# A change to a kernel

A Trainium2 kernel in raw Bass for eight cores. Each change is traced through the code before it is run; then its result is given, and at the end why.

## The reference

~~~python
import jax, jax.numpy as jnp
from jax import lax
import numpy as np
D_MODEL = 4096
BATCH = 4
SEQ = 4096
DEPTH = 1
MEM_LEN = 256
MIX_WIDTH = D_MODEL
GROUP_DIM = 128
CONV_WIDTH = MIX_WIDTH // 2
SCONV_WIDTH = MIX_WIDTH - CONV_WIDTH
N_CONV_GROUPS = CONV_WIDTH // GROUP_DIM
N_SCONV_HEADS = SCONV_WIDTH // GROUP_DIM
IN_WIDTH = 2 * CONV_WIDTH + 3 * SCONV_WIDTH
CONV_KERNEL = 31
SHORT_KERNEL = 3
FFN_KERNEL = 3
D_FF = ((8 * D_MODEL // 3 + 255) // 256) * 256
N_XATTN_HEADS = 4
XATTN_HEAD_DIM = D_MODEL // N_XATTN_HEADS
EPS = 1e-6
kernel_name = "hybrid_conformer_shortconv_xattn_convffn"
def rms_norm(x, g):
    xf = x.astype(jnp.float32)
    y = xf * lax.rsqrt(jnp.mean(xf * xf, axis=-1, keepdims=True) + EPS)
    return (y * g.astype(jnp.float32)).astype(x.dtype)
def group_layer_norm(x, g, b, group):
    shape = x.shape
    xf = x.astype(jnp.float32).reshape(*shape[:-1], shape[-1] // group, group)
    mu = jnp.mean(xf, axis=-1, keepdims=True)
    xc = xf - mu
    var = jnp.mean(xc * xc, axis=-1, keepdims=True)
    y = (xc * lax.rsqrt(var + EPS)).reshape(shape)
    return (y * g.astype(jnp.float32) + b.astype(jnp.float32)).astype(x.dtype)
def causal_dwconv(x, w):
    K = w.shape[0]
    T = x.shape[1]
    xp = jnp.pad(x, ((0, 0), (K - 1, 0), (0, 0)))
    y = xp[:, 0:T, :] * w[0]
    for k in range(1, K):
        y = y + xp[:, k:k + T, :] * w[k]
    return y
def setup_inputs(seed: int = 0) -> dict:
    key = jax.random.key(seed)
    ks = jax.random.split(key, 24)
    def nrm(k, shape, scale):
        return jax.random.normal(k, shape, jnp.float32) * scale
    def gain(k, shape):
        return 1.0 + 0.02 * jax.random.normal(k, shape, jnp.float32)
    L = DEPTH
    return {
        "x": nrm(ks[0], (BATCH, SEQ, D_MODEL), 1.0),
        "mem": nrm(ks[1], (BATCH, MEM_LEN, D_MODEL), 1.0),
        "g_mix": gain(ks[2], (L, D_MODEL)),
        "w_in": nrm(ks[3], (L, D_MODEL, IN_WIDTH), D_MODEL ** -0.5),
        "conv_a_w": nrm(ks[4], (L, CONV_KERNEL, CONV_WIDTH), CONV_KERNEL ** -0.5),
        "conv_a_b": nrm(ks[5], (L, CONV_WIDTH), 0.02),
        "ln_a_g": gain(ks[6], (L, CONV_WIDTH)),
        "ln_a_b": nrm(ks[7], (L, CONV_WIDTH), 0.02),
        "conv_b_w": nrm(ks[8], (L, SHORT_KERNEL, SCONV_WIDTH), SHORT_KERNEL ** -0.5),
        "w_out": nrm(ks[9], (L, MIX_WIDTH, D_MODEL), MIX_WIDTH ** -0.5),
        "g_xattn": gain(ks[10], (L, D_MODEL)),
        "g_mem": gain(ks[11], (D_MODEL,)),
        "w_q": nrm(ks[12], (L, D_MODEL, D_MODEL), D_MODEL ** -0.5),
        "w_k": nrm(ks[13], (L, D_MODEL, D_MODEL), D_MODEL ** -0.5),
        "w_v": nrm(ks[14], (L, D_MODEL, D_MODEL), D_MODEL ** -0.5),
        "w_o": nrm(ks[15], (L, D_MODEL, D_MODEL), D_MODEL ** -0.5),
        "g_ffn": gain(ks[16], (L, D_MODEL)),
        "w_gate": nrm(ks[17], (L, D_MODEL, D_FF), D_MODEL ** -0.5),
        "w_up": nrm(ks[18], (L, D_MODEL, D_FF), D_MODEL ** -0.5),
        "conv_f_w": nrm(ks[19], (L, FFN_KERNEL, D_FF), FFN_KERNEL ** -0.5),
        "w_down": nrm(ks[20], (L, D_FF, D_MODEL), D_FF ** -0.5),
        "g_final": gain(ks[21], (D_MODEL,)),
    }
def reference(x, mem, g_mix, w_in, conv_a_w, conv_a_b, ln_a_g, ln_a_b, conv_b_w,
              w_out, g_xattn, g_mem, w_q, w_k, w_v, w_o, g_ffn, w_gate, w_up,
              conv_f_w, w_down, g_final):
    B, T, D = x.shape
    M = mem.shape[1]
    memn = rms_norm(mem, g_mem)
    splits = [CONV_WIDTH, 2 * CONV_WIDTH, 2 * CONV_WIDTH + SCONV_WIDTH,
              2 * CONV_WIDTH + 2 * SCONV_WIDTH]
    h = x
    for l in range(DEPTH):
        xn = rms_norm(h, g_mix[l])
        proj = xn @ w_in[l]
        a_val, a_gate, b_gate, c_gate, b_h = jnp.split(proj, splits, axis=-1)
        u = a_val * jax.nn.sigmoid(a_gate)
        u = causal_dwconv(u, conv_a_w[l]) + conv_a_b[l]
        u = jax.nn.silu(group_layer_norm(u, ln_a_g[l], ln_a_b[l], GROUP_DIM))
        v = b_gate * causal_dwconv(c_gate * b_h, conv_b_w[l])
        mix = jnp.concatenate([u, v], axis=-1)
        h = h + mix @ w_out[l]
        xn = rms_norm(h, g_xattn[l])
        q = (xn @ w_q[l]).reshape(B, T, N_XATTN_HEADS, XATTN_HEAD_DIM)
        k = (memn @ w_k[l]).reshape(B, M, N_XATTN_HEADS, XATTN_HEAD_DIM)
        vm = (memn @ w_v[l]).reshape(B, M, N_XATTN_HEADS, XATTN_HEAD_DIM)
        s = jnp.einsum('bthd,bmhd->bhtm', q.astype(jnp.float32), k.astype(jnp.float32))
        p = jax.nn.softmax(s * (XATTN_HEAD_DIM ** -0.5), axis=-1).astype(vm.dtype)
        o = jnp.einsum('bhtm,bmhd->bthd', p, vm).reshape(B, T, D)
        h = h + o @ w_o[l]
        xn = rms_norm(h, g_ffn[l])
        g = causal_dwconv(xn @ w_gate[l], conv_f_w[l])
        f = jax.nn.silu(g) * (xn @ w_up[l])
        h = h + f @ w_down[l]
    return rms_norm(h, g_final)
~~~

## The kernel

This version passes the check below. Parts that the changes do not touch are left out, as marked.

~~~python
import numpy as np
from collections import deque
from contextlib import ExitStack
import concourse.bass as bass
import concourse.mybir as mybir
from concourse.bass_utils import run_bass_kernel_spmd
F32 = mybir.dt.float32
BF16 = mybir.dt.bfloat16
ALU = mybir.AluOpType
AF = mybir.ActivationFunctionType
AX = mybir.AxisListType
D = 4096
SEQ = 4096
TOK_CORE = 2048
HALO = 32
HT = 1024
MEM = 256
INW = 10240
DFF = 11008
FC = 86
EPS = 1e-6
NW = 6
AW = 1058
NSLOT = 130
DP = [(0, 16), (16, 16), (32, 12), (44, 16), (60, 16), (76, 10)]
P_GMIX, P_GX, P_GF, P_GFIN, P_GMEM = 0, 32, 64, 96, 128
P_CAW = 160
P_CAB = P_CAW + 16 * 31
P_LNG = P_CAB + 16
P_LNB = P_LNG + 16
P_CBW = P_LNB + 16
P_CFW = P_CBW + 48
P_MASK = P_CFW + FC * 3
P_EPS = P_MASK + 1
NPAR = P_EPS + 1
class T:
    __slots__ = ("name", "w", "r", "dsem", "dcount")
    def __init__(self, name):
        self.name = name
        self.w = None
        self.r = {}
        self.dsem = None
        self.dcount = 0
class Eng:
    def __init__(self, name):
        self.name = name
        self.count = 0
        self.ops = []
        self.waited = {}
class Prog:
    def __init__(self):
        self.engs = {n: Eng(n) for n in ("pe", "act", "dve", "pool", "sp")}
        self.dsems = []
    def _deps(self, eng, reads, writes):
        need = {}
        def add(ev):
            if ev is None:
                return
            sk, v = ev
            if sk == "pe" and eng.name == "pe":
                return
            if eng.waited.get(sk, 0) < v and need.get(sk, 0) < v:
                need[sk] = v
        for t in reads:
# ... lines 65 to 72 left out
    def op(self, en, fn, reads=(), writes=()):
# ... lines 74 to 76 left out
        ev = (en, eng.count)
        eng.ops.append(("op", fn, waits, None))
        for t in reads:
            if t.r.get(ev[0], 0) < ev[1]:
# ... lines 81 to 85 left out
    def dma(self, en, out, in_, semT, reads=(), writes=()):
        eng = self.engs[en]
        waits = self._deps(eng, reads, writes)
        if semT.dsem is None:
            semT.dsem = "d%d" % len(self.dsems)
            self.dsems.append(semT.dsem)
        semT.dcount += 1
        ev = (semT.dsem, 16 * semT.dcount)
        def fn(e):
            i = e.dma_start(out=out, in_=in_)
            return i, i
        eng.ops.append(("dma", fn, waits, semT.dsem))
        for t in reads:
            if t.r.get(ev[0], 0) < ev[1]:
                t.r[ev[0]] = ev[1]
        for t in writes:
            t.w = ev
            t.r = {}
        return ev
    def wait_all(self, en, tiles):
        eng = self.engs[en]
        waits = self._deps(eng, [], tiles)
        eng.ops.append(("wait", None, waits, None))
    def emit(self, nc, es):
        sems = {}
        for n in list(self.engs) + self.dsems:
            sems[n] = es.enter_context(nc.semaphore("s_" + n))
        block = es.enter_context(nc.Block())
        hw = {"pe": block.tensor, "act": block.scalar, "dve": block.vector,
              "pool": block.gpsimd, "sp": block.sync}
        def make(en):
            eng = self.engs[en]
            def body(e):
                for kind, fn, waits, sig in eng.ops:
                    if kind == "wait":
                        for sk, v in waits:
                            e.wait_ge(sems[sk], v)
                        continue
                    if kind == "dma" or len(waits) == 0:
                        for sk, v in waits:
                            e.wait_ge(sems[sk], v)
# ... lines 127 to 140 left out
class BG:
    def __init__(self):
        self.q = deque()
    def add(self, cost, fn):
        self.q.append((cost, fn))
    def run(self, budget):
        while self.q and budget > 0:
            cost, fn = self.q.popleft()
            fn()
            budget -= cost
    def drain(self):
        self.run(1e9)
def build():
    nc = bass.Bass("TRN2", target_bir_lowering=False)
    def din(name, shp):
        return nc.dram_tensor(name, shp, F32, kind="ExternalInput").ap()
    xin = din("xin", [32, 128, HALO + TOK_CORE])
    memin = din("memin", [16, 128, 2 * MEM])
    par_d = din("params", [128, NPAR])
    id_d = din("ident", [128, 128])
    w_in = din("w_in", [80, 128, 4096])
    w_out = din("w_out", [32, 128, 4096])
    w_qt = din("w_q", [4, 16, 128, 2048])
    w_k = din("w_k", [32, 128, 4096])
    w_v = din("w_v", [32, 128, 4096])
    w_o = din("w_o", [4, 16, 128, 2048])
    w_gate = din("w_gate", [FC, 128, 4096])
    w_up = din("w_up", [FC, 128, 4096])
    w_down = din("w_down", [32, 128, FC * 128])
    out_f = nc.dram_tensor("out", [2, 32 * 128 * HT], F32, kind="ExternalOutput").ap()
    out0 = out_f[0].rearrange("(c p t) -> c p t", c=32, p=128)
    out1 = out_f[1].rearrange("(b p t) -> b p t", b=2, p=128)
    def scrd(name, shp, dt):
        return nc.dram_tensor(name, shp, dt, kind="Internal").ap()
    h0_scr = scrd("h0_scr", [32, 128, 64 + HT], F32)
    h1_scr = scrd("h1_scr", [2, 128, 32 * 512], F32)
    hx_scr = scrd("hx_scr", [32, 128, HT], BF16)
    mix_scr = scrd("mix_scr", [32, 128, 2 + TOK_CORE], BF16)
    f0_scr = scrd("f0_scr", [128, FC * HT], BF16)
    f1_scr = scrd("f1_scr", [2, 128, FC * 512], BF16)
    kt_scr = scrd("kt_scr", [4, 128, 8 * MEM], BF16)
    vt_scr = scrd("vt_scr", [4, 128, 8 * MEM], BF16)
    g_scr = scrd("g_scr", [2, 128, 64 * MEM], BF16)
    vw_scr = scrd("vw_scr", [32, 128, 8 * 128], BF16)
    pg = Prog()
    es = ExitStack()
    es.enter_context(nc.allow_low_precision("bf16 matmul operands with fp32 PSUM accumulation"))
    def sb(name, shape, dt):
        return es.enter_context(nc.sbuf_tensor(name, shape, dt))
    NR0 = 32 * (HALO + HT)
    NR1 = 32 * (HT + 2)
    RR = sb("RR", [128, NR0 + NR1], BF16)
    R = [RR[:, 0:NR0].rearrange("p (c t) -> p c t", c=32), RR[:, NR0:NR0 + NR1].rearrange("p (c t) -> p c t", c=32)]
    wsl = [sb("wsl%d" % i, [128, 2048], BF16) for i in range(NW)]
    par = sb("par", [128, NPAR], F32)
    identB = sb("identB", [128, 128], BF16)
    onesB = sb("onesB", [128, 128], BF16)
    onesF = sb("onesF", [128, 128], F32)
    xs0 = sb("st0", [128, HALO + HT], F32)
    st = [xs0[:, 0:HT + 2], sb("st1", [128, HT], F32)[:, :]]
    hst = [sb("hst%d" % i, [128, HT + 2], F32) for i in range(2)]
    uhist = sb("uhist", [128, 16, 30], F32)
    cbhist = sb("cbhist", [128, 16, 2], F32)
    ghist = sb("ghist", [128, FC, 2], F32)
    misc = sb("misc", [128, 2 * HT + 4], BF16)
    arena = sb("arena", [128, 4, AW], F32)
    yc = sb("yc", [128, HT + 2], F32)
    a3f = sb("a3f", [128, 2304], BF16)
    sm = sb("sm", [128, 36], F32)
    ps = es.enter_context(nc.psum_tensor("ps", [128, 8, 512], F32))
    RT = [[T("R%d_%d" % (i, c)) for c in range(32)] for i in range(2)]
    RgT = [[T("Rg%d_%d" % (i, c)) for c in range(8)] for i in range(2)]
    wT = [T("w%d" % i) for i in range(NW)]
    parT, constT = T("par"), T("const")
    stT = [T("st0"), T("st1")]
    hstT = [T("hst0"), T("hst1")]
    uhT = [T("uh%d" % j) for j in range(16)]
    cbhT = [T("cbh%d" % j) for j in range(16)]
    ghT = [T("gh%d" % j) for j in range(FC)]
    kvoT = [T("kvo0"), T("kvo1")]
    arT = [T("ar%d" % i) for i in range(4)]
    ycT = T("yc")
    sqT, mixoT = T("sq"), T("mixo")
    smT = T("sm")
    bkT = [T("bk%d" % i) for i in range(8)]
    hD = [[T("hD%d_%d" % (i, c)) for c in range(32)] for i in range(2)]
    mixD = [[T("mixD%d_%d" % (i, c)) for c in range(32)] for i in range(2)]
    fD = [[T("fD%d_%d" % (i, c)) for c in range(FC)] for i in range(2)]
    ktD = [T("ktD%d" % i) for i in range(32)]
    vtD = [T("vtD%d" % i) for i in range(32)]
    gD = [[T("gD%d_%d" % (i, j)) for j in range(16)] for i in range(4)]
    vwD = [[T("vwD%d_%d" % (i, h)) for h in range(4)] for i in range(16)]
    u_, y_, cb_, sg_ = [arena[:, i, :] for i in range(4)]
    uT, yT, cbT, sgT = arT
    kvo = [misc[:, 0:512], misc[:, 512:1024]]
    sq_ = a3f[:, 0:1056]
    mixo = a3f[:, 1152:2208]
    psf = ps[:, :, :].rearrange("p a b -> p (a b)")
    IN = [(3, 352, 0), (2, 512, 0)]
    ST = [(3, 342, 30), (2, 512, 0)]
    MN = [(2, 512, 32), (2, 512, 0)]
    NST = [HT + 2, HT]
    HB = [0, HT + 2]
    def hap(H, oc):
        if H == 0:
            return h0_scr[oc][:, 62:64 + HT]
        return h1_scr[:, :, oc * 512:(oc + 1) * 512].rearrange("b p t -> p b t")
    def h2(ap, H):
        return ap if H == 0 else ap.rearrange("p (b t) -> p b t", b=2)
    def acc(H):
        if H == 0:
            i = nxt("acc0", 2)
            return [3 * i, 3 * i + 1, 3 * i + 2]
        i = nxt("acc1", 3)
        return [2 * i, 2 * i + 1]
    def av(bk, nb, n):
        return ps[:, bk[0]:bk[0] + nb, 0:n]
    def bT(bk):
        return [bkT[b] for b in bk]
    def v(ap, nb):
        return ap.rearrange("p (b n) -> p b n", b=nb)
    def pc(col):
        return par[:, col:col + 1]
    cnt = {"w": 0, "acc0": 0, "acc1": 0, "kv": 0, "ring": 0, "aux": 0, "tb": 0}
    def nxt(key, n):
        i = cnt.get(key, 0) % n
        cnt[key] = i + 1
        return i
    def act(out, in_, func, reads, writes, **kw):
        def fn(e):
            i = e.activation(out=out, in_=in_, func=func, **kw)
            return i, i
        pg.op("act", fn, reads=reads, writes=writes)
    def tt(out, in0, in1, op, reads, writes):
        def fn(e):
            i = e.tensor_tensor(out=out, in0=in0, in1=in1, op=op)
            return i, i
        pg.op("dve", fn, reads=reads, writes=writes)
    def stt(out, in0, scalar, in1, op0, op1, reads, writes):
        def fn(e):
            i = e.scalar_tensor_tensor(out=out, in0=in0, scalar=scalar, in1=in1, op0=op0, op1=op1)
            return i, i
        pg.op("dve", fn, reads=reads, writes=writes)
    def ts(out, in0, s1, s2, op0, op1, reads, writes):
        def fn(e):
            if s2 is None:
                i = e.tensor_scalar(out=out, in0=in0, scalar1=s1, scalar2=None, op0=op0)
            else:
                i = e.tensor_scalar(out=out, in0=in0, scalar1=s1, scalar2=s2, op0=op0, op1=op1)
            return i, i
        pg.op("dve", fn, reads=reads, writes=writes)
    def recip(out, in_, reads, writes):
        def fn(e):
            i = e.reciprocal(out=out, in_=in_)
            return i, i
        pg.op("dve", fn, reads=reads, writes=writes)
    def mms(lst, reads, writes):
        def fn(e):
            first = last = None
            for (out, lhsT, rhs, s, t) in lst:
                last = e.matmul(out, lhsT=lhsT, rhs=rhs, start=s, stop=t)
                if first is None:
                    first = last
            return first, last
        pg.op("pe", fn, reads=reads, writes=writes)
    def trs(lst, reads, writes):
        def fn(e):
            first = last = None
            for (out, in_, idn) in lst:
                last = e.transpose(out, in_, idn)
                if first is None:
                    first = last
            return first, last
        pg.op("pe", fn, reads=reads, writes=writes)
    def wload(src, n):
        si = nxt("w", NW)
        pg.dma("pool", wsl[si][:, 0:n], src, wT[si], reads=(), writes=(wT[si],))
        return si
    def wload_bf(src, n, dT):
        si = nxt("w", NW)
        pg.dma("pool", wsl[si][:, 0:n], src, wT[si], reads=dT, writes=(wT[si],))
        return si
    def chunk(wd, oc, H, r, geo, k0, nk, bk=None):
        nb, n, base = geo
        bk = acc(H) if bk is None else bk
# ... lines 326 to 339 left out
    def ring(name):
        lst = ring_lists[name]
        for _ in lst:
            rec = lst[nxt("ring_" + name, len(lst))]
            if rec[2].name not in busy:
                busy.add(rec[2].name)
                return rec
        raise RuntimeError("no free buffer")
    def free(rec):
        busy.discard(rec[2].name)
# ... lines 350 to 361 left out
    def f_init(e):
        e.memset(onesB[:, :], 1.0 / 128.0)
        e.memset(cb_[:, 0:32], 0.0)
        i = e.memset(onesF[:, :], 1.0 / 128.0)
        return i, i
    pg.op("dve", f_init, writes=[constT, cbT])
    def rstd_from(psap, psT, dst, dT):
        act(dst, psap, AF.Sqrt, psT + [parT], [dT], bias=pc(P_EPS), scale=1.0 / 32.0)
        recip(dst, dst, [], [dT])
    def inherit(dst, srcs):
        for t in srcs:
            evs = list(t.r.items()) + ([t.w] if t.w is not None else [])
            for sk, val in evs:
                if dst.r.get(sk, 0) < val:
                    dst.r[sk] = val
# ... lines 377 to 414 left out
    def memf(c):
        return R[1][:, c // 2, (c % 2) * 512:(c % 2 + 1) * 512].bitcast(F32)
    def memn(c):
        return R[1][:, 16 + c // 4, (c % 4) * MEM:(c % 4 + 1) * MEM]
    def mem_items(bg):
        def load():
            for g in range(4):
                pg.dma("sp", R[1][:, 4 * g:4 * g + 4, 0:1024].bitcast(F32),
                       memin[4 * g:4 * g + 4].rearrange("c p t -> p c t"), RgT[1][g],
                       writes=RT[1][4 * g:4 * g + 4])
        bg.add(0.1, load)
        def sqs(c):
            act(sq_[:, 0:MEM], memf(c), AF.Square, [RT[1][c // 2]], [sqT])
            mms([(ps[:, 7, 0:MEM], onesB[:, :], sq_[:, 0:MEM], c == 0, c == 31)], [sqT, constT], [bkT[7]])
# ... lines 429 to 431 left out
        def nm(c):
            stt(memn(c), memf(c), pc(P_GMEM + c), st[1][:, 0:MEM],
                ALU.mult, ALU.mult, [RT[1][c // 2], stT[1], parT], [RT[1][16 + c // 4]])
        for c in range(32):
            bg.add(0.45, lambda c=c: nm(c))
    def kv_unit(wd, dstD, dscr, e_):
        bk, bkt = aux_bank()
        dst = ps[:, bk, 0:256]
        for kh in range(2):
            si = wload(wd[e_][:, kh * 2048:(kh + 1) * 2048], 2048)
            mms([(dst, wsl[si][:, kk * 128:(kk + 1) * 128], memn(kh * 16 + kk),
                  kh == 0 and kk == 0, kh == 1 and kk == 15) for kk in range(16)],
                [wT[si]] + RT[1][16 + kh * 4:20 + kh * 4], bkt)
        kb = nxt("kv", 2)
        act(kvo[kb][:, 0:MEM], dst, AF.Copy, bkt, [kvoT[kb]])
        pg.dma("act", dscr[e_ // 8][:, (e_ % 8) * MEM:(e_ % 8 + 1) * MEM], kvo[kb][:, 0:MEM], kvoT[kb],
               reads=(kvoT[kb],), writes=(dstD[e_],))
    def aux_bank():
        i = 6 + nxt("aux", 2)
        return i, [bkT[i]]
    KT = hst[0][:, 0:HT].bitcast(BF16)
    VT = hst[1][:, 0:HT].bitcast(BF16)
    def kt_load(h):
        if h < 4:
            pg.dma("sp", KT, kt_scr[h], hstT[0], reads=ktD[8 * h:8 * h + 8], writes=(hstT[0],))
    def vt_load(h):
        if h < 4:
            pg.dma("sp", VT, vt_scr[h], hstT[1], reads=vtD[8 * h:8 * h + 8], writes=(hstT[1],))
    def g_unit(h, dp):
        bk, bkt = aux_bank()
        si = wload(w_qt[h, dp], 2048)
# ... lines 463 to 475 left out
        si = wload(w_o[h, db], 2048)
# ... lines 477 to 488 left out
    def stat_finish(H, bk=None):
        nb, n, _ = ST[H]
        bk = acc(H) if bk is None else bk
        mms([(ps[:, bk[b], 0:n], onesF[:, :], st[H][:, b * n:(b + 1) * n], True, True) for b in range(nb)],
            [stT[H], constT], bT(bk))
        rstd_from(av(bk, nb, n), bT(bk), v(st[H][:, :], nb), stT[H])
    def xstat_items(bg):
        bufs = {}
        def load(c):
            rec = ring("in")
            pg.dma("sp", rec[0][:, 0:HT], xin[c][:, HALO + HT:HALO + 2 * HT], rec[2], writes=rec[1])
            bufs[c] = rec
# ... lines 501 to 517 left out
    def norm_items(bg, H, gcol, r, srcs, rname, lead=1):
        bufs = {}
        n, base = NST[H], ST[H][2]
        def load(c):
            rec = ring(rname)
            src, dT = srcs(c)
            pg.dma("sp", rec[0][:, 0:n], src, rec[2], reads=dT, writes=rec[1])
            bufs[c] = rec
        def item(c):
            if c == 0:
                for q in range(lead):
                    load(q)
            if c + lead < 32:
                load(c + lead)
            rec = bufs.pop(c)
            free(rec)
            buf, bT_, _ = rec
            stt(R[r][:, c, base:base + n], buf[:, 0:n], pc(gcol + c), st[H][:, :], ALU.mult, ALU.mult,
                bT_ + [stT[H], parT], [RT[r][c]])
        for c in range(32):
            bg.add(1.25, lambda c=c: item(c))
    def load_R(r, scr, dT, H, nk, rbase, c0, n, k0=0):
        out = []
        for g in range((nk + 3) // 4):
            m = min(4, nk - 4 * g)
            def fn(g=g, m=m):
                pg.dma("sp", R[r][:, 4 * g:4 * g + m, rbase:rbase + n],
                       scr[k0 + 4 * g:k0 + 4 * g + m, :, c0:c0 + n].rearrange("c p t -> p c t"),
                       RgT[r][g], reads=dT[H][k0 + 4 * g:k0 + 4 * g + m], writes=RT[r][4 * g:4 * g + m])
            out.append(fn)
        return out
    fT = [T("f%d" % i) for i in range(NSLOT)]
    fsem = [T("fsem%d" % i) for i in range(24)]
    def f_loads(b, k0, k1):
        out = []
        k = k0
        while k < k1:
            s0 = (86 * b + k) % NSLOT
            m = min(8, k1 - k, NSLOT - s0)
            def fn(k=k, s0=s0, m=m):
                if b < 2:
                    g = 86 * b + k
                    src, rd = f0_scr[:, g * 512:(g + m) * 512], fD[0][g // 2:(g + m + 1) // 2]
                else:
                    src, rd = f1_scr[b - 2][:, k * 512:(k + m) * 512], fD[1][k:k + m]
                pg.dma("sp", RR[:, s0 * 512:(s0 + m) * 512], src, fsem[nxt("fsem", 24)], reads=rd,
                       writes=fT[s0:s0 + m])
            out.append(fn)
            k += m
        return out
    def ln_a1(jj, bk=None):
        H = jj // 16
        nb, n, _ = ST[H]
        o = 0 if H == 0 else 2
        bk = acc(H) if bk is None else bk
        mms([(ps[:, bk[b], 0:n], onesF[:, :], y_[:, o + b * n:o + (b + 1) * n], True, True)
             for b in range(nb)], [yT, constT], bT(bk))
        return bk
    def ln_a2(jj, bk):
        H = jj // 16
        nb, n, _ = ST[H]
        o = 0 if H == 0 else 2
        w = nb * n
        tt(v(yc[:, 0:w], nb), v(y_[:, o:o + w], nb), av(bk, nb, n), ALU.subtract, [yT] + bT(bk), [ycT])
        act(sq_[:, 0:w], yc[:, 0:w], AF.Square, [ycT], [sqT])
    def ln_b(jj, bk=None):
        H, j = jj // 16, jj % 16
        nb, n, _ = ST[H]
# ... lines 586 to 595 left out
    def conv_items(cq, j, H):
        w0 = 2 if H else 0
        n = HT if H else HT + 2
        colw = P_CAW + j * 31
        def first():
            ts(y_[:, w0:w0 + n], u_[:, w0:w0 + n], pc(colw), pc(P_CAB + j), ALU.mult, ALU.add, [uT, parT], [yT])
        def tap(k):
            stt(y_[:, w0:w0 + n], u_[:, w0 + k:w0 + k + n], pc(colw + k), y_[:, w0:w0 + n], ALU.mult, ALU.add,
                [uT, parT], [yT])
        cq.add(1.0, first)
        for k in range(1, 31):
            cq.add(1.0, lambda k=k: tap(k))
    cq = BG()
    def mix_group(jj, slot_hook):
        H, j = jj // 16, jj % 16
        ga = IN[H]
        gb_ = ((3, 343, 27), IN[1])[H]
        def wchunk(oc, geo):
            if oc in early and H == 0:
                return early.pop(oc)
            return chunk(w_in, oc, H, H, geo, 0, 32)
        def rs(ap, aT):
            if H == 0:
                tt(ap, ap, xs0[:, HALO + HT - ap.shape[1]:HALO + HT], ALU.mult, [stT[0]], aT)
        nb, n, o = gb_
        W = nb * n
# ... lines 622 to 640 left out
        col = P_CBW + j * 3
# ... lines 642 to 652 left out
        W = nb * n
# ... lines 654 to 674 left out
    def mix_tail(oc):
        if oc == 0:
            ln_b(30, [6, 7])
        if oc < 3:
            cq.run(8)
        elif oc == 3:
            cq.drain()
            ln_a2(31, ln_a1(31, [6, 7]))
        elif oc == 4:
            ln_b(31, [6, 7])
    def res_chunk(H, oc, pv, bks, nb, rec, first, stv, bf=None):
# ... lines 686 to 704 left out
    def xload(H, rname):
        rec = ring(rname)
        def go(oc):
            c0 = 30 + HB[H]
            pg.dma("sp", rec[0][:, 0:NST[H]], xin[oc][:, c0:c0 + NST[H]], rec[2], writes=rec[1])
            return rec
        return go
    def hload(H, oc, rec):
        pg.dma("sp", h2(rec[0][:, 0:NST[H]], H), hap(H, oc), rec[2], reads=(hD[H][oc],), writes=rec[1])
        return rec
    def out_stage0():
        nb, n, _ = ST[0]
        bufs = {}
        for q in range(2):
            bufs[q] = xload(0, "o0")(q)
        for oc in range(32):
            bk = chunk(w_out, oc, 0, 0, ST[0], 0, 32)
            if oc + 2 < 32:
                bufs[oc + 2] = xload(0, "o0")(oc + 2)
            res_chunk(0, oc, av(bk, nb, n), bT(bk), nb, bufs.pop(oc), oc == 0, st[0][:, :],
                      bf=(R[1][:, oc, 0:HT + 2], [RT[1][oc]], None))
            mix_tail(oc)
    XB = [5, 6]
    def out1_units():
        bufs = {}
        def unit(oc):
            if oc == 0:
                bufs[0] = xload(1, "x1")(0)
            if oc + 1 < 32:
                bufs[oc + 1] = xload(1, "x1")(oc + 1)
            bk = chunk(w_out, oc, 1, 1, ST[1], 0, 32, bk=XB)
            res_chunk(1, oc, av(bk, 2, 512), bT(bk), 2, bufs.pop(oc), oc == 0, st[1][:, :],
                      bf=(sq_[:, 0:HT], [sqT], None))
            pg.dma("act", hx_scr[oc], sq_[:, 0:HT], sqT, reads=(sqT,), writes=(hxD[oc],))
        return [lambda oc=oc: unit(oc) for oc in range(32)]
    P_ = a3f
    TW = (114, 128)
    PT_T = ([sqT, mixoT], [sqT])
    def stat_col(H):
        tw = TW[H]
        nt = (9, 8)[H]
        bk, bkt = aux_bank() if H == 0 else (7, [bkT[7]])
        mms([(ps[0:tw, bk, 2 * i:2 * i + 2], st[H][:, i * tw:(i + 1) * tw], onesF[:, 0:2], True, True)
             for i in range(nt)], [stT[H], constT], bkt)
        rc = sm[0:tw, 24:24 + nt]
        act(rc, ps[0:tw, bk, 0:2 * nt].rearrange("p (t u) -> p t u", u=2)[:, :, 0], AF.Sqrt, bkt + [parT], [smT],
            bias=par[0:tw, P_EPS:P_EPS + 1], scale=1.0 / 32.0)
        recip(rc, rc, [], [smT])
        ts(rc, rc, 1.0 / 32.0, None, ALU.mult, None, [], [smT])
# ... lines 754 to 768 left out
        for (dst, src, b_, a_) in ev:
            act(dst, src, AF.Copy, [b_], [a_])
    def s_unit(H, p, tg, b0, mid=None):
# ... lines 772 to 792 left out
        def fm(e):
            i = e.reduce_max(out=sm[0:tw, 0:nt], in_=S3, axis=AX.X)
            return i, i
# ... lines 796 to 804 left out
    NPF = 12
    def pf_rec(i):
        o = (8 + 2 * i) * 1056
        return (RR[:, o:o + 2052].bitcast(F32), RT[0][8 + 2 * i:10 + 2 * i], pfT[i])
    pfT = [T("pf%d" % i) for i in range(NPF)]
    def s_stage0():
        stat_col(0)
        bufs = {i: pf_rec(i) for i in range(NPF)}
        pend = None
        for ui, (p, tg) in enumerate([(p, tg) for p in range(2) for tg in ((0, 3), (3, 3), (6, 3))]):
            s_unit(0, p, tg, 3 * (ui % 2), mid=None if pend is None else (lambda a=pend: t_unit(0, *a)))
            for i in (2 * ui, 2 * ui + 1):
                hload(0, i, bufs[i])
            pend = (p, tg)
        t_unit(0, *pend)
        return bufs
    def pv_mm(H, oc, bk):
        nb, n, _ = ST[H]
        si = wload_bf(vw_scr[oc], 1024, vwD[oc // 2])
        lst = []
        for i in range(8):
            lw = wsl[si][:, i * 128:(i + 1) * 128]
            prow = arena[:, i // 2, :].bitcast(BF16)
            for b in range(nb):
                c0 = (i % 2) * NST[H] + b * n
                lst.append((ps[:, bk[b], 0:n], lw, prow[:, c0:c0 + n], i == 0, i == 7))
        mms(lst, [wT[si]] + arT, bT(bk))
    def pv_stage0(bufs, hook):
        nb, n, _ = ST[0]
        for oc in range(32):
            if 12 <= oc + 3 < 32:
                bufs[oc + 3] = hload(0, oc + 3, ring("att"))
            bk = acc(0)
            pv_mm(0, oc, bk)
            res_chunk(0, oc, av(bk, nb, n), bT(bk), nb, bufs.pop(oc), oc == 0, st[0][:, :],
                      bf=(R[0][:, oc, 30:HT + 32], [RT[0][oc]], pc(P_GF + oc)))
            hook(oc)
        stat_finish(0)
    def att1_units():
        out = []
        st_ = {"pend": None}
        for p in range(2):
            for t0 in range(0, 8, 2):
                def su(p=p, t0=t0):
                    if st_["pend"] is None:
                        stat_col(1)
                    else:
                        t_unit(1, *st_["pend"])
                    s_unit(1, p, (t0, 2), 5)
                    st_["pend"] = (p, (t0, 2))
                out.append(su)
        out.append(lambda: t_unit(1, *st_["pend"]))
        bufs = {}
        def pvu(oc):
            if oc == 0:
                bufs[0] = hload(1, 0, ring("x1"))
            if oc + 1 < 32:
                bufs[oc + 1] = hload(1, oc + 1, ring("x1"))
            pv_mm(1, oc, XB)
            res_chunk(1, oc, av(XB, 2, 512), bT(XB), 2, bufs.pop(oc), oc == 0, st[1][:, :],
                      bf=(R[1][:, oc, 0:HT], [RT[1][oc]], pc(P_GF + oc)))
        for oc in range(32):
            out.append(lambda oc=oc: pvu(oc))
        out.append(lambda: stat_finish(1, XB))
        return out
    GB = [(cb_, [cbT]), (u_, [uT])]
    GC = [(yc[:, 0:HT], [ycT]), (y_[:, 0:HT], [yT])]
    MO = [(sq_[:, 0:HT], sqT), (mixo[:, 0:HT], mixoT)]
    mif = misc[:, :].bitcast(F32)
    def gu_stage(H, hook):
        for fc in range(FC):
            if H == 0:
                gb, gbT, gc, gcT, mo, moT = yc, [ycT], mif[:, 0:HT], kvoT, mixo[:, 0:HT], mixoT
                bg_, bu_ = [0, 1, 2], [3, 4]
            else:
                (gb, gbT), (gc, gcT), (mo, moT) = GB[fc % 2], GC[fc % 2], MO[fc % 2]
                bg_ = bu_ = None
            nb, n, _ = ST[H]
            bk = chunk(w_gate, fc, H, H, ST[H], 0, 32, bk=bg_)
            if H == 0:
                tt(v(gb[:, 0:HT + 2], nb), v(st[0][:, :], nb), av(bk, nb, n), ALU.mult, [stT[0]] + bT(bk), gbT)
                act(gb[:, 0:2], gb[:, 0:2], AF.Identity, [parT], gbT, scale=pc(P_MASK))
                act(ghist[:, fc, :], gb[:, HT:HT + 2], AF.Copy, gbT, [ghT[fc]])
            else:
                act(gb[:, 0:2], ghist[:, fc, :], AF.Copy, [ghT[fc]], gbT)
                tt(v(gb[:, 2:2 + HT], nb), v(st[1][:, :], nb), av(bk, nb, n), ALU.mult, [stT[1]] + bT(bk), gbT)
            col = P_CFW + fc * 3
            ts(gc, gb[:, 0:HT], pc(col), None, ALU.mult, None, gbT + [parT], gcT)
            for k in (1, 2):
                stt(gc, gb[:, k:k + HT], pc(col + k), gc, ALU.mult, ALU.add, gbT + [parT], gcT)
            act(gc, gc, AF.Silu, [], gcT)
            tt(gc, gc, st[H][:, (2 - 2 * H):(2 - 2 * H) + HT], ALU.mult, [stT[H]], gcT)
            bk = chunk(w_up, fc, H, H, MN[H], 0, 32, bk=bu_)
            tt(v(mo, 2), v(gc, 2), av(bk, 2, 512), ALU.mult, gcT + bT(bk), [moT])
            if H == 0:
                pg.dma("sp", f0_scr[:, fc * HT:(fc + 1) * HT], mo, moT, reads=(moT,), writes=(fD[H][fc],))
            else:
                pg.dma("sp", f1_scr[:, :, fc * 512:(fc + 1) * 512].rearrange("b p t -> p b t"), v(mo, 2), moT,
                       reads=(moT,), writes=(fD[H][fc],))
            hook(fc)
    outT = [T("o%d" % c) for c in range(32)]
    keepb = []
    for i in range(22):
        s0 = 84 + 2 * i
        keepb.append((RR[:, s0 * 512:(s0 + 2) * 512].bitcast(F32), fT[s0:s0 + 2], T("kp%d" % i)))
    for i in range(10):
        t = T("kq%d" % i)
        src = yc[:, (i - 8) * 512:(i - 7) * 512] if i >= 8 else arena[:, i // 2, (i % 2) * 512:(i % 2 + 1) * 512]
        keepb.append((src, [t], t))
    def piece_mm(bk, b, oc, k0, m, wk, first, last):
        si = wload(w_down[oc][:, wk * 128:(wk + m) * 128], m * 128)
        lst, rd = [], []
        for kk in range(m):
            k = k0 + kk
            for q in range(len(bk)):
                sl = (86 * b + k * len(bk) + q) % NSLOT
                rd.append(fT[sl])
                lst.append((ps[:, bk[q], :], wsl[si][:, kk * 128:(kk + 1) * 128], RR[:, sl * 512:(sl + 1) * 512],
                            first and kk == 0, last and kk == m - 1))
        mms(lst, [wT[si]] + rd, bT(bk))
    DPB = [[(0, 16), (16, 6), (22, 16), (38, 5)], [(0, 16), (16, 16), (32, 12), (44, 16), (60, 16), (76, 10)]]
    def dn_mm(b, oc, banks, head):
        pcs = DPB[b // 2]
        cut = len(pcs) // 2
        if oc not in banks:
            if b < 2:
                i = nxt("dnp", 4)
                banks[oc] = [2 * i, 2 * i + 1]
            else:
                banks[oc] = [nxt("dnb", 8)]
        for i, (k0, m) in enumerate(pcs):
            if head is None or (i < cut) == head:
                piece_mm(banks[oc], b, oc, k0, m, k0 + (43 * b if b < 2 else 0), i == 0, i == len(pcs) - 1)
    def stat_rows(banks, stv, svT):
        nb = len(banks)
        mms([(ps[:, banks[q], :], onesF[:, :], stv[:, q * 512:(q + 1) * 512], True, True) for q in range(nb)],
            [svT, constT], bT(banks))
        rstd_from(av(banks, nb, 512), bT(banks), v(stv, nb), svT)
    def sq_acc(o, oT, pv, bks, stv, svT, first, nb):
        if first:
            act(stv, o, AF.Square, oT, [svT])
        else:
            act(pv, v(o, nb), AF.Square, oT, bks)
            tt(v(stv, nb), v(stv, nb), pv, ALU.add, bks, [svT])
    def dn_half0(b):
        NF = 3
        stv, svT = st[0][:, 0:HT], stT[0]
        bufs, banks = {}, {}
        def load(oc):
            rec = ring("big")
            pg.dma("sp", rec[0][:, 0:HT], h0_scr[oc][:, 64:64 + HT], rec[2], reads=(hD[0][oc],), writes=rec[1])
            bufs[oc] = rec
        for q in range(3):
            load(q)
        for fn in f_loads(b, 66 if b == 0 else 44, 86):
            fn()
        for oc in range(NF):
            dn_mm(b, oc, banks, True)
        nl = f_loads(b + 1, 0, 44)
        for oc in range(32):
            dn_mm(b, oc, banks, False if oc < NF else None)
            if oc + 3 < 32:
                load(oc + 3)
            bk = banks[oc]
            rec = bufs.pop(oc)
            free(rec)
            o, oT = rec[0][:, 0:HT], rec[1]
            pv = av(bk, 2, 512)
            tt(v(o, 2), v(o, 2), pv, ALU.add, bT(bk), oT)
            pg.dma("act", h0_scr[oc][:, 64:64 + HT], o, rec[2], reads=oT, writes=(hD[0][oc],))
            if b == 1:
                sq_acc(o, oT, pv, bT(bk), stv, svT, oc == 0, 2)
            if nl and oc >= NF and oc % 3 == 0:
                nl.pop(0)()
        if b == 1:
            i = nxt("dnp", 4)
            stat_rows([2 * i, 2 * i + 1], stv, svT)
    def dn_half1(b, bg):
        last = b == 3
        NF = 5
        stv, svT = st[1][:, (b - 2) * 512:(b - 1) * 512], st1T[b - 2]
        bufs, banks = {}, {}
        rname = "dn" if last else "big"
        hs = h1_scr[b - 2]
        def load(i):
            rec = ring(rname)
            pg.dma("sp", rec[0][:, 0:HT], hs[:, i * HT:(i + 1) * HT], rec[2], reads=hD[1][2 * i:2 * i + 2],
                   writes=rec[1])
            bufs[i] = rec
        load(0)
        for fn in f_loads(b, 44, 86):
            fn()
        for oc in range(NF):
            dn_mm(b, oc, banks, True)
        nl = f_loads(b + 1, 0, 44) if b == 2 else []
        for oc in range(32):
            dn_mm(b, oc, banks, False if oc < NF else None)
            i, q = oc // 2, oc % 2
            if q == 0 and i + 1 < 16:
                load(i + 1)
            bk = banks[oc]
            rec = bufs[i]
            src = rec[0][:, q * 512:(q + 1) * 512]
            pv = ps[:, bk[0]:bk[0] + 1, :]
            o, oT = (keepb[oc][0], keepb[oc][1]) if last else (src, rec[1])
            tt(v(o, 1), v(src, 1), pv, ALU.add, bT(bk) + rec[1], oT)
            sq_acc(o, oT, pv, bT(bk), stv, svT, oc == 0, 1)
            if q == 1:
                free(rec)
                if not last:
                    pg.dma("act", hs[:, i * HT:(i + 1) * HT], rec[0][:, 0:HT], rec[2], reads=rec[1],
                           writes=hD[1][2 * i:2 * i + 2])
            if nl and oc >= NF and oc % 3 == 0:
                nl.pop(0)()
            if oc % 4 != 3:
                bg.run(1.0)
        if last:
            bg.drain()
        stat_rows([nxt("dnb", 8)], stv, svT)
        if last:
            for c in range(32):
# ... lines 1026 to 1032 left out
        def fin():
            rc, dst, muls = bufs.pop(0)
            free(rc)
            for (sl, gcol, sv, sT) in muls:
                o = rc[0][:, sl:sl + sv.shape[1]]
                stt(o, o, pc(gcol), sv, ALU.mult, ALU.mult, [sT, parT], rc[1])
            t = T("of")
            allout.append(t)
            pg.dma("sp", dst, rc[0][:, 0:HT], rc[2], reads=rc[1], writes=(t,))
        def item(i):
            src, dT, dst, muls = lst[i]
            if bufs:
                fin()
            rec = ring(rname())
            pg.dma("sp", rec[0][:, 0:HT], src, rec[2], reads=dT, writes=rec[1])
            bufs.append((rec, dst, muls))
            if i == len(lst) - 1:
                fin()
# ... lines 1051 to 1056 left out
    xstat_items(bgs)
    norm_items(bgn, 1, P_GMIX, 1, lambda c: (xin[c][:, HALO + HT:HALO + 2 * HT], []), "in")
    kvs = [(w_k, ktD, kt_scr, e_) for e_ in range(32)] + [(w_v, vtD, vt_scr, e_) for e_ in range(32)]
    def hook0(s):
        if s < 8:
            bg0.run(7.0)
        elif s < 50:
            bg0.drain()
            if kvs:
                kv_unit(*kvs.pop(0))
            if kvs and s % 2 == 0:
                kv_unit(*kvs.pop(0))
            bgs.run(1.3)
        else:
            while kvs:
                kv_unit(*kvs.pop(0))
            bgs.drain()
            bgn.run(3.0 if s % 5 == 4 else 1.3)
# ... lines 1075 to 1082 left out
    hxD = [T("hx%d" % c) for c in range(32)]
    ld = load_R(0, mix_scr, mixD, 0, 32, 30, 0, HT + 2)
    def hook1(s):
        for _ in range(2 if s % 3 < 2 else 1):
            if gvw:
                f, h, i = gvw.pop(0)
                f(h, i)
        if s >= 40 and s % 4 == 0 and ld:
            ld.pop(0)()
    for jj in range(16, 32):
        mix_group(jj, hook1)
    while gvw:
        f, h, i = gvw.pop(0)
        f(h, i)
    while ld:
        ld.pop(0)()
    out_stage0()
    pre = s_stage0()
    ld = load_R(1, mix_scr, mixD, 1, 32, 0, HT + 2, HT)
    def hook_pv(oc):
        if oc >= 16 and oc % 2 == 0 and ld:
            ld.pop(0)()
    pv_stage0(pre, hook_pv)
    o1, a1 = out1_units(), att1_units()
    ldx = load_R(1, hx_scr, [None, hxD], 1, 32, 0, 0, HT)
    def hook_gu(fc):
        if fc >= 2 and o1:
            o1.pop(0)()
            if not o1:
                for fn in ldx:
                    fn()
        elif fc >= 37 and a1:
            a1.pop(0)()
    gu_stage(0, hook_gu)
    assert not o1 and not a1
    for sl in range(66):
        inherit(fT[sl], RT[0][sl * 512 // 1056:(sl * 512 + 511) // 1056 + 1])
    ld = f_loads(0, 0, 66)
    def hookg(fc):
        if fc >= 20 and fc % 4 == 0 and ld:
            ld.pop(0)()
    gu_stage(1, hookg)
    for sl in range(66, NSLOT):
        q0 = (sl - 66) * 512
        inherit(fT[sl], RT[1][q0 // 1026:(q0 + 511) // 1026 + 1])
    bgf = BG()
    dn_half0(0)
    dn_half0(1)
    for t in st1T:
        inherit(t, [stT[1]])
    ring_lists["dn"] = e_hst + [e_mi]
    rn = ["big"]
    fin_items(bgf, [(h0_scr[c][:, 64:64 + HT], [hD[0][c]], out0[c], [(0, P_GFIN + c, st[0][:, 0:HT], stT[0])])
                    for c in range(32)], lambda: rn[0])
    dn_half1(2, bgf)
    for i in range(10):
        inherit(keepb[22 + i][2], [ycT if i >= 8 else arT[i // 2]])
    rn[0] = "dn"
    fin_items(bgf, [(h1_scr[0][:, i * HT:(i + 1) * HT], hD[1][2 * i:2 * i + 2], out1[0][:, i * HT:(i + 1) * HT],
                     [(q * 512, P_GFIN + 2 * i + q, st[1][:, 0:512], st1T[0]) for q in range(2)])
                    for i in range(16)], lambda: rn[0])
    dn_half1(3, bgf)
    pg.wait_all("sp", hstT + [ycT] + kvoT + arT + outT + allout + hD[1] + hD[0])
    pg.emit(nc, es)
    es.close()
    return nc
def pack_params(inp, half):
    P = np.zeros((128, NPAR), np.float32)
    def pm(v):
        return np.ascontiguousarray(v.reshape(-1, 128).T)
    P[:, P_GMIX:P_GMIX + 32] = pm(inp["g_mix"][0])
    P[:, P_GX:P_GX + 32] = pm(inp["g_xattn"][0])
    P[:, P_GF:P_GF + 32] = pm(inp["g_ffn"][0])
    P[:, P_GFIN:P_GFIN + 32] = pm(inp["g_final"])
    P[:, P_GMEM:P_GMEM + 32] = pm(inp["g_mem"])
# ... lines 1158 to 1164 left out
    cfw = inp["conv_f_w"][0]
    P[:, P_CFW:P_CFW + FC * 3] = cfw.reshape(3, FC, 128).transpose(2, 1, 0).reshape(128, FC * 3)
    P[:, P_MASK] = float(half)
    P[:, P_EPS] = EPS
    return P
def tiles(w):
    k, n = w.shape
    v = w.reshape(k // 128, 128, n // 128, 128).transpose(2, 1, 0, 3)
    return np.ascontiguousarray(v).reshape(n // 128, 128, k)
def unpack(o):
    o = o.reshape(2, D * HT)
    h0 = o[0].reshape(D, HT).T
    h1 = o[1].reshape(2, 128, 32, 512).transpose(0, 3, 2, 1).reshape(HT, D)
    return np.concatenate([h0, h1], 0)
_NC_CACHE = {}
def make_in_maps(inp, ncores=8):
    x = np.asarray(inp["x"], np.float32)
    mem = np.asarray(inp["mem"], np.float32)
    raw = {k: np.asarray(inp[k], np.float32)[0] for k in
           ("w_in", "w_out", "w_q", "w_k", "w_v", "w_o", "w_gate", "w_up", "w_down")}
    wts = {k: tiles(raw[k]) for k in ("w_in", "w_out", "w_k", "w_v", "w_gate", "w_up", "w_down")}
    q = raw["w_q"].reshape(16, 2, 128, 4, 8, 128).transpose(3, 0, 5, 1, 4, 2)
    wts["w_q"] = np.ascontiguousarray(q).reshape(4, 16, 128, 2048)
# ... lines 1188 to 1206 left out
def kernel(**inputs):
    key = "full"
    if key not in _NC_CACHE:
        _NC_CACHE[key] = build()
    nc = _NC_CACHE[key]
    maps = make_in_maps(inputs, 8)
    res = run_bass_kernel_spmd(nc, maps, core_ids=list(range(8)))
    out = np.zeros((4, SEQ, D), np.float32)
    for c in range(8):
        b, half = c // 2, c % 2
        out[b, half * TOK_CORE:(half + 1) * TOK_CORE] = unpack(np.asarray(res.results[c]["out"]))
    return out
~~~

## The check

Each version is built for the chip and then run in the instruction-level simulator with its race detector on. The run must end, and the outputs must be finite and agree with the reference within bounds. A version can fail by a data race, a semaphore race, a deadlock, NaN or inf, wrong values, a read of memory that it has not written, or a refusal by the build. The simulator fills memory that was never written with NaN and refuses most reads of bytes that still belong to an earlier tile.

## Change 1, to the kernel above

~~~diff
--- before.py
+++ after.py
@@ -174,6 +174,7 @@
         return nc.dram_tensor(name, shp, dt, kind="Internal").ap()
     h0_scr = scrd("h0_scr", [32, 128, 64 + HT], F32)
     h1_scr = scrd("h1_scr", [2, 128, 32 * 512], F32)
+    wd_scr = scrd("wd_scr", [32, 128, FC * 128], BF16)
     hx_scr = scrd("hx_scr", [32, 128, HT], BF16)
     mix_scr = scrd("mix_scr", [32, 128, 2 + TOK_CORE], BF16)
     f0_scr = scrd("f0_scr", [128, FC * HT], BF16)
@@ -902,6 +903,106 @@
                 pg.dma("sp", f1_scr[:, :, fc * 512:(fc + 1) * 512].rearrange("b p t -> p b t"), v(mo, 2), moT,
                        reads=(moT,), writes=(fD[H][fc],))
             hook(fc)
+    WS = [(wsl[i][:, :], wT[i], wT[i]) for i in range(NW)] + \
+         [(arena[:, i, :].bitcast(BF16)[:, 0:2048], arT[i], T("wa%d" % i)) for i in range(4)]
+    XT = [[T("x%d_%d" % (i, g)) for g in range(4)] for i in range(4)]
+    s2T, s3T, c1T, c2T = T("s2"), T("s3"), T("c1"), T("c2")
+    def gu_fast(H, hook):
+        r0 = [RR[:, i * 8192:(i + 1) * 8192].rearrange("p (c t) -> p c t", c=16) for i in range(4)]
+        B = [[R[1][:, 16 * i:16 * i + 16, 512 * j:512 * j + 512] for j in range(2)] for i in range(2)]
+        for i in range(4):
+            for g in range(4):
+                q0 = i * 8192 + g * 2048
+                inherit(XT[i][g], RT[0][q0 // 1056:(q0 + 2047) // 1056 + 1])
+        for t in (s2T, s3T):
+            inherit(t, [hstT[0]])
+        for t in (c1T, c2T):
+            inherit(t, [hstT[1]])
+        lo, hi = RT[1][0:16], RT[1][16:32]
+        def xsum(dst, dT, a, b, op):
+            for g in range(4):
+                q = slice(4 * g, 4 * g + 4)
+                tt(dst[:, q, :], a[:, q, :], b[:, q, :], op, lo[q] + hi[q], dT(g))
+        xs = {1: (r0[2], lambda g: [XT[2][g]], B[0][0], B[1][1], ALU.add),
+              3: (r0[0], lambda g: [XT[0][g]], B[0][1], B[1][1], ALU.subtract),
+              4: (r0[1], lambda g: [XT[1][g]], B[1][0], B[0][0], ALU.subtract),
+              7: (r0[3], lambda g: [XT[3][g]], B[1][0], B[1][1], ALU.add),
+              6: (B[0][1], lambda g: lo[4 * g:4 * g + 4], B[0][0], B[0][1], ALU.add)}
+        xop = {1: (r0[2], XT[2]), 3: (r0[0], XT[0]), 4: (r0[1], XT[1]), 7: (r0[3], XT[3]),
+               6: (B[0][1], lo), 2: (B[0][0], lo), 5: (B[1][1], hi)}
+        s2, s3 = hst[0][:, 0:512], hst[0][:, 512:1024]
+        c21, c22 = hst[1][:, 0:512], hst[1][:, 512:1024]
+        cu = hst[1][:, 0:1024]
+        gb, gc = yc, mif[:, 0:HT]
+        rsv = st[1][:, 0:HT]
+        def ld(src):
+            w, wt, ws = WS[nxt("w10", 10)]
+            pg.dma("pool", w, src, ws, writes=(wt,))
+            return w, wt
+        def comb(a, b, op):
+            w, wt, _ = WS[nxt("w10", 10)]
+            tt(w, a[0], b[0], op, [a[1], b[1]], [wt])
+            return w, wt
+        def post(f):
+            g1, g2 = gb[:, 2:514], gb[:, 514:1026]
+            mo, moT = MO[f % 2]
+            act(gb[:, 0:2], ghist[:, f, :], AF.Copy, [ghT[f]], [ycT])
+            tt(g2, s3, ps[:, 5, :], ALU.add, [s3T, bkT[5]], [ycT])
+            tt(c21, s2, ps[:, 4, :], ALU.add, [s2T, bkT[4]], [c1T])
+            tt(s2, s3, s2, ALU.subtract, [s3T], [s2T])
+            tt(s2, s2, ps[:, 1, :], ALU.add, [bkT[1]], [s2T])
+            tt(s3, c21, g2, ALU.subtract, [c1T, ycT], [s3T])
+            tt(s3, s3, s2, ALU.add, [s2T], [s3T])
+            tt(g1, s3, ps[:, 7, :], ALU.add, [s3T, bkT[7]], [ycT])
+            tt(c22, s2, ps[:, 6, :], ALU.add, [s2T, bkT[6]], [c2T])
+            tt(gb[:, 2:1026], gb[:, 2:1026], rsv, ALU.mult, [stT[1]], [ycT])
+            col = P_CFW + f * 3
+            ts(gc, gb[:, 0:HT], pc(col), None, ALU.mult, None, [ycT, parT], kvoT)
+            for k in (1, 2):
+                stt(gc, gb[:, k:k + HT], pc(col + k), gc, ALU.mult, ALU.add, [ycT, parT], kvoT)
+            act(gc, gc, AF.Silu, [], kvoT)
+            tt(cu, cu, rsv, ALU.mult, [stT[1]], [c1T, c2T])
+            tt(mo, gc, cu, ALU.mult, kvoT + [c1T, c2T], [moT])
+            pg.dma("sp", f1_scr[:, :, f * 512:(f + 1) * 512].rearrange("b p t -> p b t"), v(mo, 2), moT,
+                   reads=(moT,), writes=(fD[1][f],))
+            hook(f)
+        for fc in range(FC + 1):
+            if fc < FC:
+                if fc == 0:
+                    xsum(*xs[3])
+                    xsum(*xs[4])
+                a11 = ld(w_gate[fc][:, 0:2048])
+                a22 = ld(w_up[fc][:, 2048:4096])
+                w1 = comb(a11, a22, ALU.add)
+                if fc == 0:
+                    xsum(*xs[1])
+                a12 = ld(w_gate[fc][:, 2048:4096])
+                w5 = comb(a11, a12, ALU.add)
+                w7 = comb(a12, a22, ALU.subtract)
+                if fc == 0:
+                    xsum(*xs[7])
+                a21 = ld(w_up[fc][:, 0:2048])
+                w2 = comb(a21, a22, ALU.add)
+                w6 = comb(a21, a11, ALU.subtract)
+                if fc == 0:
+                    xsum(*xs[6])
+                if fc > 0:
+                    post(fc - 1)
+                for m, (w, wt) in ((3, a11), (4, a22), (1, w1), (5, w5), (7, w7), (2, w2), (6, w6)):
+                    xo, xt = xop[m]
+                    for g in range(4):
+                        rd = [xt[g]] if len(xt) == 4 else xt[4 * g:4 * g + 4]
+                        mms([(ps[:, m, :], w[:, k * 128:(k + 1) * 128], xo[:, k, :], k == 0, k == 15)
+                             for k in range(4 * g, 4 * g + 4)], [wt] + rd, [bkT[m]])
+            if fc == FC:
+                post(fc - 1)
+            if fc < FC:
+                act(s3, ps[:, 3, :], AF.Copy, [bkT[3]], [s3T])
+                act(s2, ps[:, 2, :], AF.Copy, [bkT[2]], [s2T])
+        for t in (s2T, s3T):
+            inherit(hstT[0], [t])
+        for t in (c1T, c2T):
+            inherit(hstT[1], [t])
     outT = [T("o%d" % c) for c in range(32)]
     keepb = []
     for i in range(22):
@@ -911,8 +1012,16 @@
         t = T("kq%d" % i)
         src = yc[:, (i - 8) * 512:(i - 7) * 512] if i >= 8 else arena[:, i // 2, (i % 2) * 512:(i % 2 + 1) * 512]
         keepb.append((src, [t], t))
+    wdD = [[] for _ in range(32)]
+    wdS = [T("wds%d" % i) for i in range(NW)]
     def piece_mm(bk, b, oc, k0, m, wk, first, last):
-        si = wload(w_down[oc][:, wk * 128:(wk + m) * 128], m * 128)
+        if b < 2:
+            si = wload(w_down[oc][:, wk * 128:(wk + m) * 128], m * 128)
+            wdD[oc].append(T("wd"))
+            pg.dma("act", wd_scr[oc][:, wk * 128:(wk + m) * 128], wsl[si][:, 0:m * 128], wdS[si], reads=(wT[si],),
+                   writes=(wdD[oc][-1],))
+        else:
+            si = wload_bf(wd_scr[oc][:, wk * 128:(wk + m) * 128], m * 128, wdD[oc])
         lst, rd = [], []
         for kk in range(m):
             k = k0 + kk
@@ -956,7 +1065,7 @@
             bufs[oc] = rec
         for q in range(3):
             load(q)
-        for fn in f_loads(b, 66 if b == 0 else 44, 86):
+        for fn in f_loads(b, 0 if b == 0 else 44, 86):
             fn()
         for oc in range(NF):
             dn_mm(b, oc, banks, True)
@@ -1115,16 +1224,15 @@
             a1.pop(0)()
     gu_stage(0, hook_gu)
     assert not o1 and not a1
-    for sl in range(66):
-        inherit(fT[sl], RT[0][sl * 512 // 1056:(sl * 512 + 511) // 1056 + 1])
-    ld = f_loads(0, 0, 66)
-    def hookg(fc):
-        if fc >= 20 and fc % 4 == 0 and ld:
-            ld.pop(0)()
-    gu_stage(1, hookg)
-    for sl in range(66, NSLOT):
-        q0 = (sl - 66) * 512
-        inherit(fT[sl], RT[1][q0 // 1026:(q0 + 511) // 1026 + 1])
+    gu_fast(1, lambda fc: None)
+    for sl in range(NSLOT):
+        if sl < 64:
+            inherit(fT[sl], [XT[sl // 16][(sl % 16) // 4]])
+        elif sl < 66:
+            inherit(fT[sl], [RT[0][31]])
+        else:
+            q0 = (sl - 66) * 512
+            inherit(fT[sl], RT[1][q0 // 1026:(q0 + 511) // 1026 + 1])
     bgf = BG()
     dn_half0(0)
     dn_half0(1)
~~~

### Trace

1. The hunks, in order.
 - Hunk 1 adds DRAM `wd_scr`, bf16 [32,128,11008].
 - Hunk 2 adds `WS` (six `wsl` slots plus four arena rows as bf16), tokens `XT`, `s2T`, `s3T`, `c1T`, `c2T`, and `gu_fast`. It uses, among others, banks 1 to 7, `hst`, `yc`, `misc`, `a3f`, columns 0..32767 of `RR`, and R[1].
 - Hunk 3 makes `piece_mm` store each bf16 w_down piece to `wd_scr` for b<2 (ACT queue, semaphores `wdS`), and reload from it for b>=2.
 - Hunk 4 makes `dn_half0(0)` load f slots from 0 instead of 66.
 - Hunk 5 replaces `gu_stage(1)` and its early f loads with `gu_fast`, and redoes the `fT` inheritance.

2. `wd_scr` is about 90 MB of HBM and adds no SBUF. `WS` and the scratch are views of existing buffers. An arena row as bf16 has 2116 columns, and 0:2048 fits.

3. Does the seven-product algebra hold? With A = [gate lo, gate hi; up lo, up hi]:
 - M1=(a11+a22)(B00+B11), M2=(a21+a22)B00, M3=a11(B01-B11), M4=a22(B10-B00).
 - M5=(a11+a12)B11, M6=(a21-a11)(B00+B01), M7=(a12-a22)(B10+B11).
 - In `post`, g2 = M3+M5 and c21 = M2+M4. s2 becomes M3-M2, then M1-M2+M3.
 - s3 = c21-g2+s2 = M2+M4-M3-M5+M1-M2+M3 = M1+M4-M5. g1 adds M7, and c22 = s2+M6.

 All four blocks match. `gb[:, 2:514]` is the gate for the first 512 tokens and `514:1026` the second; `cu` holds up in the same order.

4. Are the weight layouts right? `tiles` gives [p, k*128+n], so `[:, 0:2048]` is k tiles 0..15 and `[:, 2048:4096]` is 16..31. `B[i]` takes R[1] tiles 16i..16i+15, with base 0 as in `MN[1]`. They match.

5. Is the in-place sum safe? `xs[6]` writes B[0][1]. The earlier reader of B01 is `xs[3]`, traced first on DVE. No later xs or xop reads the old B01: M2 uses B00, and M5 uses B11. M2 waits on `lo` tokens, which cover the same tiles. All five sums are traced before the first matmul. Output and in1 coincide exactly, element by element, so this is not the partial overlap described for two-port modes. This place closes.

6. The destinations r0[0..3] lie over R[0], which `gu_stage(0)` reads. `XT[i][g]` inherits `RT[0][q0//1056 : (q0+2047)//1056+1]`. For i=g=0 that is tiles 0..1. For i=3, g=3, q0=30720 gives tiles 29..31, and column 32767 is in tile 31. Every overlapped tile is covered, including reads traced earlier by `gu_stage(0)`.

7. Weight slots: each fc takes nine of ten (a11, a22, w1, a12, w5, w7, a21, w2, w6).
 - fc 0 uses 0..8. fc 1's a11 gets slot 9 and its a22 slot 0, which waits on the readers of the old a11.
 - fc 85 starts at 765%10=5. Nothing live inside one fc is overwritten.
 - `comb` reads `a[1], b[1]` and writes `wt`. A DMA into a slot has `writes=(wt,)`, and the previous DMA on that semaphore was consumed by a waiting reader first, so two are not in flight on one semaphore.
 - The body of `_deps` is partly left out, but its arguments are complete here.

8. PSUM: M3 and M2 are copied by ACT after the matmuls, with reads `bkT[3]`, `bkT[2]`. `post(fc-1)` reads banks 5, 4, 1, 7, 6 and is traced before fc's matmuls, which write each `bkT[m]`. So PE waits for every DVE or ACT read of the same bank. ACT and DVE touch different banks. Each bank's 16 matmuls have start only at k=0 and stop at k=15, with one group per bank, as the Trainium skill's PSUM page requires for accumulation. No DVE op takes two PSUM inputs; each `tt` in `post` has one at most.

9. Scratch tokens: s2 and s3 occupy hst[0] 0:512 and 512:1024; c21 and c22 occupy the same halves of hst[1]. Could s3 be overwritten too early? `act(s3, ...)` for fc is traced after `post(fc-1)`, the last user, and writes s3T. DVE-to-DVE dependencies also carry waits: `add` skips only pe on pe. The VectorE page warns that same-engine reads go stale without a semaphore, and the tokens listed supply it. The first writes wait through `inherit(t, [hstT[..]])`, and the closing `inherit(hstT[..])` hands them back to later rings.

10. Arithmetic against `gu_stage(1)`: the old path multiplied gate by st[1] before the conv and multiplied the up result by st[1]. The new one scales `gb[:, 2:1026]` and `cu` by `rsv`. History comes from `ghist[:, f, :]`, already scaled by half 0. Silu and taps are identical. `mo` alternates sq_/mixo, and its next write waits for the DMA read of `moT`. fc=86 only runs `post(85)`, so all 86 fD[1] entries are written.

11. `fT` inheritance: slot sl covers 512 columns from sl*512. Slot 17 goes to XT[1][0] (8192..10239) and slot 63 to XT[3][3]. Slots 64 and 65 cover 32768..33791, inside tile 31 (32736..33791). Slot 66 starts at 33792 = NR0, and 66..129 use the R[1] rule. All are covered.

12. f loads: b=0 now gives 11 pieces to slots 0..85; b=1's first part gives 6 (86..129), its second 6 (0..41), so 23 `fsem` uses. b=2's first piece takes index 23 and the next wraps to 0. Is index 0 still in flight? Its first DMA filled slots 0..7 for b=0, consumed by PE; slots 50..57 can be rewritten only after PE's last b=0 reads, which come later in PE order. Closed. No earlier loads were needed by `gu_fast`, and `f_loads(0,0,86)` follows all fD[0] writes.

13. `wd_scr`: b=0 writes k 0..42, and b=1 uses k0+43, so 43..85. Pieces (0,16),(16,6),(22,16),(38,5) cover all 43. Each oc collects eight tokens, and b>=2 reads them all through `reads=dT`, so DRAM read-after-write waits on full increments, as the DMA page demands. The ACT store reads wT[si], so the next load into the slot waits for it. `wdS[si]` therefore has one store in flight. The reload is bf16 to bf16 at the same columns. All waits point to earlier trace entries, so there is no cycle.

14. Later arena users (`keepb`) inherit `arT`, which `gu_fast` updates. The "big" ring list is left out, but its views of hst, yc, misc or arena would find updated tokens.

15. Remaining doubt: the sums of weights and activations are rounded once more to bf16 before multiplying, and recombination magnifies that error a few times. Accumulation, s2 and s3 stay fp32, so the error should stay at bf16 size, but the bound is not printed. No fault was found. The riskiest new access is the r0 overwrite of R[0], closed by `inherit(XT[i][g], RT[0][...])`. The forecast is a pass, with accuracy the main remaining risk.

Verdict before the run: it passes the check (chance of passing: 86 in 100).

### Result

The version passed the check. It also gave the right result on a Trainium2 chip.

## Why change 1 passed

A near version gave wrong values:

~~~text
output 0 (4, 4096, 4096): relative error 6.177e-01 (under 2e-2 is asked for); farthest at (0, 3613, 569): -2.698768377304077 for 2.8119027614593506
~~~

From that version to this one:

~~~diff
--- before.py
+++ after.py
@@ -987,4 +987,6 @@
                 if fc == 0:
                     xsum(*xs[6])
+                if fc > 0:
+                    post(fc - 1)
                 for m, (w, wt) in ((3, a11), (4, a22), (1, w1), (5, w5), (7, w7), (2, w2), (6, w6)):
                     xo, xt = xop[m]
@@ -993,5 +995,5 @@
                         mms([(ps[:, m, :], w[:, k * 128:(k + 1) * 128], xo[:, k, :], k == 0, k == 15)
                              for k in range(4 * g, 4 * g + 4)], [wt] + rd, [bkT[m]])
-            if fc > 0:
+            if fc == FC:
                 post(fc - 1)
             if fc < FC:
~~~

The rule comes from the code. A product must be read out of its bank before the next `fc` restarts that bank. Only M3 and M2 are copied out, by `act(s3, ps[:, 3, :], ...)` and `act(s2, ps[:, 2, :], ...)`. M1, M4, M5, M6 and M7 stay in banks 1, 4, 5, 6 and 7 until `post` adds them. The next trip's matmuls start at `k == 0` in those same banks. What keeps this right is `if fc > 0: post(fc - 1)`, placed before the matmul loop. The tokens `bkT[m]` then make PE wait for those reads.

The near version calls `post(fc - 1)` after the matmuls of `fc`. `s2` and `s3` still hold the products of block fc-1, while the five banks already hold those of `fc`. Blocks 0 to 84 therefore mix two blocks, and only block 85, on the trip with no matmuls, is right. The tokens follow the order in which the code is traced, so every access is ordered and no race is reported. The run ends with finite values at a relative error of 6.177e-01. The farthest element, token 3613, is local token 1565 of a second-half core, inside the H = 1 range that `gu_fast` computes. How the near version behaves on the chip was not run, but its instruction order is wrong there as well.

The trace in hindsight. The forecast was right. Step 8 decided it: it sets the bank reads of `post(fc-1)` before the matmuls of `fc` and names `bkT[m]`. Step 3 confirms the signs, and step 9 confirms that `s2` and `s3` live long enough. One step misdescribes the old code. Step 10 says that the old path multiplied the up result by st[1], but `gu_stage` multiplies the silu output, `tt(gc, gc, st[H]..., ALU.mult, ...)`, and then multiplies by the up bank. The product is the same up to rounding, so the conclusion stands. Step 15 ranks the overwrite of R[0] as the riskiest access, though the near version shows that the order of step 8 was the fragile one. Step 14 rests on the left-out ring lists, and steps 7 and 9 partly on `_deps`. The result settles step 15's doubt about extra bf16 rounding: the error stayed within the bound.

To carry over. When a loop leaves partial products in fixed PSUM banks and combines them one trip later, check that the combining reads are traced before the next trip's first `start` matmul. Tokens enforce the traced order even when that order is wrong.
